# Batched A·Bᵀ kernel: loads moved to the Activation queue, stores gathered on the sync queue, landing waits moved to GpSimd, and the Activation loop unrolled with cumulative semaphore counts

A Trainium2 kernel in Tile, reviewed for correctness before it was run.

## The reference

~~~python
import numpy as np
def setup_inputs():
    batch, m, k, n = 16, 512, 512, 512
    return {
        "a": np.random.randn(batch, m, k).astype(np.float32),
        "b": np.random.randn(batch, n, k).astype(np.float32),
    }
def reference(a: np.ndarray, b: np.ndarray) -> np.ndarray:
    return np.matmul(a, b.transpose(0, 2, 1)).astype(np.float32)
import numpy as _np_drawn
_drawn = setup_inputs
def setup_inputs():
    _np_drawn.random.seed(41569602)
    return _drawn()
~~~

## The kernel before

This version passed the check below.

~~~python
from contextlib import ExitStack
import concourse.bass as bass
import concourse.tile as tile
from concourse import bass_utils, mybir
from concourse._compat import with_exitstack
from concourse.masks import make_identity
@with_exitstack
def kernel_body(
    ctx: ExitStack,
    tc: tile.TileContext,
    a: bass.AP,
    b: bass.AP,
    out: bass.AP,
):
    nc = tc.nc
    P = 128
    batch, M, K = a.shape
    _, N, _ = b.shape
    J = M // P
    KO = K // P
    HP = P // 2
    HK = K // 2
    pairs = batch // 2
    f32 = mybir.dt.float32
    bf16 = mybir.dt.bfloat16
    NL = 7
    NO = 7
    STORES = "SSSSOSOSOSSOOOOOO"
    SW = 5
    LATE = {11: (8, 9), 13: (10, 11), 15: (12, 13)}
    def sbuf(name, shape, dtype):
        return ctx.enter_context(nc.sbuf_tensor(name, shape, dtype))
    def sem(name):
        return tc.alloc_semaphore(name)
    with tc.tile_critical(no_gpsimd_drain=True):
        ident = sbuf("ident", [P, P], bf16)
        one = sbuf("one", [P, 1], f32)
        ld = sbuf("ld", [P, NL, 2 * J, K], f32)
        ha, wa, hb, wb = (
            sbuf(name, [P, 2 * J, HK], bf16) for name in ("ha", "wa", "hb", "wb")
        )
        ta = sbuf("ta", [P, KO, 2 * J * P], bf16)
        tb = sbuf("tb", [P, KO, 2 * J * P], bf16)
        ob = sbuf("ob", [P, NO, J, N], f32)
        tp = ctx.enter_context(nc.psum_tensor("tp", [P, 4, 2 * J, P], bf16))
        ps = ctx.enter_context(nc.psum_tensor("ps", [P, 4, N], f32))
        s_set = sem("s_set")
        s_ld = [sem(f"s_ld{i}") for i in range(NL)]
        s_st = [sem(f"s_st{i}") for i in range(SW)]
        s_go = sem("s_go")
        s_of = sem("s_of")
        s_cd = sem("s_cd")
        s_wa = sem("s_wa")
        s_wb = sem("s_wb")
        s_ca = sem("s_ca")
        s_cb = sem("s_cb")
        s_da = sem("s_da")
        s_ta = sem("s_ta")
        s_tb = sem("s_tb")
        s_ea = sem("s_ea")
        s_eb = sem("s_eb")
        s_mm = sem("s_mm")
        s_pv = sem("s_pv")
        s_out = sem("s_out")
        nc.gpsimd.memset(ident[:], 0.0).then_inc(s_set, 1)
        nc.gpsimd.wait_ge(s_set, 1)
        nc.gpsimd.affine_select(
            out=ident[:], in_=ident[:], compare_op=mybir.AluOpType.not_equal, fill=1.0,
            base=0, pattern=[[-1, P]], channel_multiplier=1,
        ).then_inc(s_set, 1)
        def load(n, engine=nc.sync):
            u, slot = n // 2, n % NL
            src = (a if n % 2 == 0 else b)[2 * u:2 * u + 2].rearrange(
                "e (p j) k -> (e p) j k", j=2 * J
            )
            if n >= NL:
                nc.sync.wait_ge(s_cd, n - NL + 2)
            engine.dma_start(ld[:, slot], src).then_inc(s_ld[slot], 16)
        def landed(n):
            if n < STORES.count("S"):
                return s_st[n % SW], 16 * (n // SW + 1)
            slot = (n - STORES.count("S") + 2) % NL
            return s_ld[slot], 16 * (len(range(slot, 2 * pairs, NL)) + 1 + (n - STORES.count("S") >= NL))
        def store(n):
            engine = nc.gpsimd if n < STORES.count("S") else nc.sync
            engine.wait_ge(s_out, n + 1)
            engine.dma_start(
                out[n].rearrange("(p j) n -> p j n", j=J), ob[:, n % NO]
            ).then_inc(landed(n)[0], 16)
        load(0)
        load(1, nc.scalar)
        for n in range(2, NL):
            load(n)
        for n in range(2 * pairs):
            nc.sync.wait_ge(s_ld[n % NL], 16 * (n // NL + 1)).then_inc(s_go, 1)
            if n > 0 and n + NL - 1 < 2 * pairs:
                load(n + NL - 1)
            for m in LATE.get(n, ()):
                store(m)
        store(batch - 2)
        n_st = n_of = 0
        nc.gpsimd.wait_ge(s_ld[0], 32)
        for what in STORES:
            if what == "S":
                store(n_st)
                n_st += 1
            else:
                nc.gpsimd.wait_ge(*landed(n_of)).then_inc(s_of, 1)
                n_of += 1
        def taker(engine):
            return lambda s, n: engine.wait_ge(s, n).then_inc(s, -n)
        dve = nc.vector.engine
        take = taker(nc.vector)
        nc.vector.nop().then_inc(s_eb, 2)
        nc.vector.nop().then_inc(s_da, 1)
        nc.vector.wait_ge(s_set, 2)
        with nc.Fori(0, pairs, engines=[dve]) as u:
            for x, (h, w, s_c, s_w) in enumerate(
                ((ha, wa, s_ca, s_wa), (hb, wb, s_cb, s_wb))
            ):
                src = ld[:, bass.ds((u * 2 + x) % NL, 1)].rearrange("p o j k -> p (o j) k")
                take(s_go, 1)
                if x == 0:
                    take(s_da, 1)
                nc.vector.tensor_copy(
                    out=h[:, :J, :], in_=src[:, :J, :HK]
                ).then_inc(s_cd, 1)
                nc.vector.tensor_copy(
                    out=h[:, J:, :], in_=src[:, J:, :HK]
                ).then_inc(s_c, 1)
                nc.vector.tensor_copy(out=w[:], in_=src[:, :, HK:]).then_inc(s_w, 1)
            for ko in range(KO):
                if ko == 0:
                    take(s_wa, 1)
                    take(s_da, 1)
                    nc.vector.tensor_copy(out=ha[:], in_=wa[:]).then_inc(s_ca, 1)
                take(s_tb, 1)
                if ko == 1:
                    take(s_wb, 1)
                    nc.vector.tensor_copy(out=hb[:], in_=wb[:]).then_inc(s_cb, 1)
                nc.vector.tensor_copy(
                    out=tb[:, ko, :],
                    in_=tp[:, 2 + ko % 2].rearrange("k j p -> k (j p)"),
                ).then_inc(s_eb, 1)
        act = nc.scalar.engine
        take = taker(nc.scalar)
        nc.scalar.nop().then_inc(s_ea, 2)
        nc.scalar.nop().then_inc(s_of, NO)
        nc.scalar.copy(out=one[:], in_=nc.const_aps.tensor(1.0, (P, 1), f32))
        with nc.Fori(0, pairs, engines=[act]) as u:
            for ko in range(KO):
                if ko < KO - 1:
                    nc.scalar.wait_ge(s_ta, ko + 1)
                else:
                    take(s_ta, KO)
                for e in range(2):
                    c = nc.scalar.copy(
                        out=ta[:, ko, e * J * P:(e + 1) * J * P].rearrange(
                            "k (j p h) -> k j p h", j=J, h=2
                        ),
                        in_=tp[:, ko % 2, :, e * HP:(e + 1) * HP].rearrange(
                            "k (h j) p -> k j p h", h=2
                        ),
                    )
                c.then_inc(s_ea, 1)
            for e in range(2):
                take(s_of, 1)
                dst = ob[:, bass.ds((u * 2 + e) % NO, 1)].rearrange("m o j n -> m (o j) n")
                for j in range(J):
                    if j < J - 1:
                        nc.scalar.wait_ge(s_mm, j + 1)
                    else:
                        take(s_mm, J)
                    c = nc.scalar.copy(
                        out=dst[:, j, :].rearrange("m (p j) -> m p j", j=2 * J),
                        in_=ps[:, j, :].rearrange("m (j p) -> m p j", j=2 * J),
                    )
                    if e == 0:
                        c.then_inc(s_pv, 1)
                    elif j in (0, J - 1):
                        c.then_inc(s_out, 1)
        pe = nc.tensor.engine
        take = taker(nc.tensor)
        with nc.Fori(0, pairs, engines=[pe]):
            with nc.Fori(0, 2, engines=[pe]):
                for x, (h, s_c, s_t, s_e) in enumerate(
                    ((ha, s_ca, s_ta, s_ea), (hb, s_cb, s_tb, s_eb))
                ):
                    take(s_c, 1)
                    for g in range(2):
                        take(s_e, 1)
                        for j in range(2 * J):
                            t = nc.tensor.transpose(
                                tp[:, 2 * x + g, j, :], h[:, j, g * P:(g + 1) * P], ident[:]
                            )
                            if x == 1 and g == 0 and j == 0:
                                t.then_inc(s_da, 1)
                        t.then_inc(s_t, 1)
            for e in range(2):
                for jj in range(0, J, 2):
                    if e == 1:
                        take(s_pv, 2)
                    for kk in range(0, KO, 2):
                        for j in (jj, jj + 1):
                            for ko in (kk, kk + 1):
                                if (e, jj, j) == (0, 0, 0) and ko >= 2:
                                    nc.tensor.wait_ge(s_ea, ko - 1)
                                    nc.tensor.wait_ge(s_eb, ko - 1)
                                t = nc.tensor.matmul(
                                    ps[:, j, :],
                                    ta[:, ko, (e * J + j) * P:(e * J + j + 1) * P],
                                    tb[:, ko, :].rearrange("k (j p) -> k j p", j=2 * J)[
                                        :, :, e * HP:(e + 1) * HP
                                    ],
                                    start=(ko == 0),
                                    stop=(ko == KO - 1),
                                )
                            if kk == KO - 2:
                                t.then_inc(s_mm, 1)
    with tc.tile_critical(sync_engine=act, no_gpsimd_drain=True):
        for n in range(batch - NO, batch - 1):
            nc.scalar.wait_ge(*landed(n))
    waits = nc.cur_bb.bb.instructions[-1]
    last = nc.sync.dma_start(
        out[batch - 1].rearrange("(p j) n -> p j n", j=J), ob[:, (batch - 1) % NO]
    )
    tc.add_manual_dep(
        last.ins,
        waits.name,
        mybir.DependencyInfo(mybir.DependencyClass.NoSync, mybir.DependencyReason.DATA),
        reason="order of issue",
    )
_INS = ['a', 'b']
_OUTS = [((16, 512, 512), 'float32')]
def kernel(**inputs):
    import numpy as _np
    import concourse.bacc as _bacc
    import concourse.tile as _tile
    from concourse import mybir as _mybir
    from concourse.bass_utils import run_bass_kernel_spmd as _run
    nc = _bacc.Bacc("TRN2", target_bir_lowering=False, num_devices=1)
    arrays, args = {}, []
    for name in _INS:
        a = _np.ascontiguousarray(inputs[name])
        if a.dtype.kind in "iu":
            a = a.astype(_np.int64)
        arrays[f"in_{name}_dram"] = a
        args.append(nc.dram_tensor(f"in_{name}_dram", a.shape, _mybir.dt.from_np(a.dtype), kind="ExternalInput").ap())
    for i, (shape, dtype) in enumerate(_OUTS):
        dt = _mybir.dt.from_np(_np.dtype(dtype))
        args.append(nc.dram_tensor(f"out_{i}_dram", shape, dt, kind="ExternalOutput").ap())
    with _tile.TileContext(nc) as tc:
        kernel_body(tc, *args)
    r = _run(nc, [arrays], core_ids=[0])
    got = tuple(r.results[0][f"out_{i}_dram"] for i in range(len(_OUTS)))
    return got[0]
~~~

## The change

The change simplifies how DMA work is divided among the queues. The Activation engine issues nearly all loads, refilling two slots per trip once that trip's A transposes are done. The sync queue issues all stores in order, and GpSimd only turns landed loads into `s_go` counts. The Activation loop becomes straight-line code, so waits on `s_ta` and `s_mm` use absolute counts, and each output buffer is guarded by its own store semaphore instead of a credit counter.

~~~diff
--- before.py
+++ after.py
@@ -24,11 +24,8 @@
     f32 = mybir.dt.float32
     bf16 = mybir.dt.bfloat16
     NL = 7
     NO = 7
-    STORES = "SSSSOSOSOSSOOOOOO"
-    SW = 5
-    LATE = {11: (8, 9), 13: (10, 11), 15: (12, 13)}
     def sbuf(name, shape, dtype):
         return ctx.enter_context(nc.sbuf_tensor(name, shape, dtype))
     def sem(name):
         return tc.alloc_semaphore(name)
@@ -45,12 +42,10 @@
         tp = ctx.enter_context(nc.psum_tensor("tp", [P, 4, 2 * J, P], bf16))
         ps = ctx.enter_context(nc.psum_tensor("ps", [P, 4, N], f32))
         s_set = sem("s_set")
         s_ld = [sem(f"s_ld{i}") for i in range(NL)]
-        s_st = [sem(f"s_st{i}") for i in range(SW)]
+        s_st = [sem(f"s_st{i}") for i in range(NO)]
         s_go = sem("s_go")
-        s_of = sem("s_of")
-        s_cd = sem("s_cd")
         s_wa = sem("s_wa")
         s_wb = sem("s_wb")
         s_ca = sem("s_ca")
         s_cb = sem("s_cb")
@@ -67,47 +62,30 @@
         nc.gpsimd.affine_select(
             out=ident[:], in_=ident[:], compare_op=mybir.AluOpType.not_equal, fill=1.0,
             base=0, pattern=[[-1, P]], channel_multiplier=1,
         ).then_inc(s_set, 1)
-        def load(n, engine=nc.sync):
+        def load(n, engine):
             u, slot = n // 2, n % NL
             src = (a if n % 2 == 0 else b)[2 * u:2 * u + 2].rearrange(
                 "e (p j) k -> (e p) j k", j=2 * J
             )
-            if n >= NL:
-                nc.sync.wait_ge(s_cd, n - NL + 2)
             engine.dma_start(ld[:, slot], src).then_inc(s_ld[slot], 16)
         def landed(n):
-            if n < STORES.count("S"):
-                return s_st[n % SW], 16 * (n // SW + 1)
-            slot = (n - STORES.count("S") + 2) % NL
-            return s_ld[slot], 16 * (len(range(slot, 2 * pairs, NL)) + 1 + (n - STORES.count("S") >= NL))
+            return s_st[n % NO], 16 * (n // NO + 1)
         def store(n):
-            engine = nc.gpsimd if n < STORES.count("S") else nc.sync
-            engine.wait_ge(s_out, n + 1)
-            engine.dma_start(
+            nc.sync.wait_ge(s_out, n + 1)
+            nc.sync.dma_start(
                 out[n].rearrange("(p j) n -> p j n", j=J), ob[:, n % NO]
             ).then_inc(landed(n)[0], 16)
-        load(0)
-        load(1, nc.scalar)
+        load(0, nc.scalar)
+        load(1, nc.sync)
         for n in range(2, NL):
-            load(n)
+            load(n, nc.scalar)
         for n in range(2 * pairs):
-            nc.sync.wait_ge(s_ld[n % NL], 16 * (n // NL + 1)).then_inc(s_go, 1)
-            if n > 0 and n + NL - 1 < 2 * pairs:
-                load(n + NL - 1)
-            for m in LATE.get(n, ()):
-                store(m)
-        store(batch - 2)
-        n_st = n_of = 0
-        nc.gpsimd.wait_ge(s_ld[0], 32)
-        for what in STORES:
-            if what == "S":
-                store(n_st)
-                n_st += 1
-            else:
-                nc.gpsimd.wait_ge(*landed(n_of)).then_inc(s_of, 1)
-                n_of += 1
+            nc.gpsimd.wait_ge(s_ld[n % NL], 16 * (n // NL + 1)).then_inc(s_go, 1)
+        nc.sync.wait_ge(s_ld[0], 32)
+        for n in range(batch - 1):
+            store(n)
         def taker(engine):
             return lambda s, n: engine.wait_ge(s, n).then_inc(s, -n)
         dve = nc.vector.engine
         take = taker(nc.vector)
@@ -121,11 +99,9 @@
                 src = ld[:, bass.ds((u * 2 + x) % NL, 1)].rearrange("p o j k -> p (o j) k")
                 take(s_go, 1)
                 if x == 0:
                     take(s_da, 1)
-                nc.vector.tensor_copy(
-                    out=h[:, :J, :], in_=src[:, :J, :HK]
-                ).then_inc(s_cd, 1)
+                nc.vector.tensor_copy(out=h[:, :J, :], in_=src[:, :J, :HK])
                 nc.vector.tensor_copy(
                     out=h[:, J:, :], in_=src[:, J:, :HK]
                 ).then_inc(s_c, 1)
                 nc.vector.tensor_copy(out=w[:], in_=src[:, :, HK:]).then_inc(s_w, 1)
@@ -142,18 +118,13 @@
                     out=tb[:, ko, :],
                     in_=tp[:, 2 + ko % 2].rearrange("k j p -> k (j p)"),
                 ).then_inc(s_eb, 1)
         act = nc.scalar.engine
-        take = taker(nc.scalar)
         nc.scalar.nop().then_inc(s_ea, 2)
-        nc.scalar.nop().then_inc(s_of, NO)
         nc.scalar.copy(out=one[:], in_=nc.const_aps.tensor(1.0, (P, 1), f32))
-        with nc.Fori(0, pairs, engines=[act]) as u:
+        for u in range(pairs):
             for ko in range(KO):
-                if ko < KO - 1:
-                    nc.scalar.wait_ge(s_ta, ko + 1)
-                else:
-                    take(s_ta, KO)
+                nc.scalar.wait_ge(s_ta, KO * u + ko + 1)
                 for e in range(2):
                     c = nc.scalar.copy(
                         out=ta[:, ko, e * J * P:(e + 1) * J * P].rearrange(
                             "k (j p h) -> k j p h", j=J, h=2
@@ -162,18 +133,19 @@
                             "k (h j) p -> k j p h", h=2
                         ),
                     )
                 c.then_inc(s_ea, 1)
+            for n in (2 * u + NL, 2 * u + NL + 1):
+                if n < 2 * pairs:
+                    load(n, nc.scalar)
             for e in range(2):
-                take(s_of, 1)
-                dst = ob[:, bass.ds((u * 2 + e) % NO, 1)].rearrange("m o j n -> m (o j) n")
+                n = 2 * u + e
+                if n >= NO:
+                    nc.scalar.wait_ge(*landed(n - NO))
                 for j in range(J):
-                    if j < J - 1:
-                        nc.scalar.wait_ge(s_mm, j + 1)
-                    else:
-                        take(s_mm, J)
+                    nc.scalar.wait_ge(s_mm, J * n + j + 1)
                     c = nc.scalar.copy(
-                        out=dst[:, j, :].rearrange("m (p j) -> m p j", j=2 * J),
+                        out=ob[:, n % NO, j, :].rearrange("m (p j) -> m p j", j=2 * J),
                         in_=ps[:, j, :].rearrange("m (j p) -> m p j", j=2 * J),
                     )
                     if e == 0:
                         c.then_inc(s_pv, 1)
~~~

## The check

The check is the build for the chip, then a run in the instruction-level simulator with its race detector on. The run must end, and the outputs must be finite and agree with the reference within bounds. The ways it can end:

A. it passes
B. a data race: two accesses to the same memory (SBUF, PSUM or DRAM) that nothing orders, a PSUM bank conflict among them
C. a semaphore race: a wait that different increments can meet, or an increment or clear that is not ordered with a wait and can change what the wait sees
D. deadlock or hang: instructions wait on each other for ever, whether the build finds the cycle, the simulator stops, or the run times out
E. NaN or inf turns up in an output or on the way
F. wrong values: finite, but they differ from the reference by more than the check allows
G. a read of memory that was never written or still holds another tile's data, or an access out of bounds
H. the build refuses the kernel: no space, an operand or instruction that the hardware rules do not allow, or a check of the builder such as low-precision accumulation
I. the chip stops the program with an error

## The review, before the run

**Refill of `ld` (highest risk).** `s_cd` is gone, so a refill is guarded only by the Activation wait `nc.scalar.wait_ge(s_ta, KO * u + ko + 1)` at ko=3, which is count 4u+4.
- Loads 2u+7 and 2u+8 go to slots 2u%7 and (2u+1)%7. Their previous occupants are loads 2u and 2u+1, both read by VectorE in trip u.
- The fourth `s_ta` of a trip comes from the second PE half, which first takes the second `s_ca`. That count is raised by `tensor_copy(out=ha[:], in_=wa[:])`.
- In VectorE program order this copy follows all six reads of `ld`, including the `wb` copy from the B slot. Both slots are therefore free.
- This relies on in-order completion within VectorE. The old `s_cd` guard relied on the same thing: load 7 waited for the first copy of load 1, which stood for the `w` copy of load 0.
- `s_ca` alternates strictly. Each raise needs an `s_da` that PE sends after its previous take, so a take cannot consume a wrong raise.

**Least trusted place.** `load(n, nc.scalar)` follows ScalarE copies, and its guard is a wait issued before those copies. `wait_ge` stands ahead of the load on the same queue, so the DMA cannot be issued before it passes. If the wait were folded into the copy, the DMA might overtake it. Nothing shown does that. The refill does not need those copies to have finished.

**Load coverage.** Loads 0–6 are issued up front. Trips 0 to 3 issue 7,8 / 9,10 / 11,12 / 13,14, and trip 4 issues 15. Every load is issued well before its consuming trip.

**`s_ld`.** GpSimd waits for 16, 32 and 48 in load order. Load n+7 follows that wait through `s_go`, VectorE, PE and ScalarE. The sync wait `wait_ge(s_ld[0], 32)` is not ordered before load 14's increment. However, load 14 cannot be issued until load 7 has landed, so only load 7 can bring the count to 32. The old GpSimd wait had the same property.

**`ob` reuse.** `if n >= NO: nc.scalar.wait_ge(*landed(n - NO))` matches `s_st[n % NO]` at 16·(n//7+1). `s_st[0]` serves stores 0, 7 and 14 with waits 16, 32 and 48. Store 7 needs `s_out` ≥ 8, which follows the wait for 16, so the increments do not mix. Stores 9–14 are awaited at the end, and stores 7 and 8 are awaited by outputs 14 and 15.

**`s_out`.** There are two raises per trip, at e=1 j=0 and j=3. The first covers the e=0 output by ScalarE order. Store n waits for n+1. The final store keeps its ordering after the critical section.

**Counts.** `s_ta` gets 4 raises per trip and `s_mm` gets 4 per e. The waits 4u+ko+1 and 4n+j+1 match exactly, ending at 32 and 64. PE never reads either one. `s_ea` and `s_pv` are unchanged, and each take still pairs with its raise.

**Deadlock.** Sync waits for load 7, which ScalarE issues in trip 0 before any evacuation or store wait. Output 7 in trip 3 waits for store 0, which needs only trip 0's `s_out`. Output 14 needs store 7, released in trip 3. There is no cycle.

**PSUM.** Trip u+1 matmuls follow ScalarE's first two `ta` copies of that trip, which follow the e=1 evacuation in ScalarE order. The e=1 matmuls still take `s_pv`. Each `ps` and `tp` index is one bank.

**Build.** No reference to `s_cd`, `s_of`, `STORES`, `SW` or `LATE` remains. All `load` calls pass an engine, and ScalarE no longer uses `take`. SBUF use is about 200 KiB per partition, as before. `ob[:, n % NO, j, :]` has the same layout as the old dynamic slice.

**Numerics.** The bf16 casts, the fp32 accumulation and the output permutation are untouched.

A 79%, B 9%, C 5%, D 3%, E 0.5%, F 1%, G 1%, H 1%, I 0.5%
Forecast: A

## The result

The version passed the check. It also gave the right result on a Trainium2 chip.

## An earlier try

An earlier version of this change failed with a semaphore race:

~~~text
SemaphoreRace: Activation (I-263) waits for semaphore $108 s_st0 >= 16, which can be met by SP (I-87) (incremented it to 16) and also by SP (I-97) (incremented it to 32): on hardware the wait may pass after either.
~~~

From that version to this one:

~~~diff
--- before.py
+++ after.py
@@ -25,8 +25,6 @@
     bf16 = mybir.dt.bfloat16
     NL = 7
     NO = 7
-    EARLY = 8
-    SW = 5
     def sbuf(name, shape, dtype):
         return ctx.enter_context(nc.sbuf_tensor(name, shape, dtype))
     def sem(name):
@@ -45,7 +43,7 @@
         ps = ctx.enter_context(nc.psum_tensor("ps", [P, 4, N], f32))
         s_set = sem("s_set")
         s_ld = [sem(f"s_ld{i}") for i in range(NL)]
-        s_st = [sem(f"s_st{i}") for i in range(SW)]
+        s_st = [sem(f"s_st{i}") for i in range(NO)]
         s_go = sem("s_go")
         s_wa = sem("s_wa")
         s_wb = sem("s_wb")
@@ -72,10 +70,7 @@
             )
             engine.dma_start(ld[:, slot], src).then_inc(s_ld[slot], 16)
         def landed(n):
-            if n < EARLY:
-                return s_st[n % SW], 16 * (n // SW + 1)
-            slot = (n - EARLY + 2) % NL
-            return s_ld[slot], 16 * (len(range(slot, 2 * pairs, NL)) + 1 + (n - EARLY >= NL))
+            return s_st[n % NO], 16 * (n // NO + 1)
         def store(n):
             nc.sync.wait_ge(s_out, n + 1)
             nc.sync.dma_start(
~~~

## Why

**Store semaphores.** The earlier try decides this place. It had `SW = 5`, so stores 0 and 5 both raised `s_st[0]`. The only wait on that semaphore for 16 was `landed(0)`, which ScalarE meets at output 7: trip u=3, e=1, where `n - NO` is 0. Store 5's own wait asks for `s_out` at 6, which trip 2 gives, and SP waits on no store, so store 5 could be in flight before that wait. The tool names increments to 16 and to 32, which are stores 0 and 5. The Trainium skill, "DMA: Bandwidth & Descriptors", says that early engine completions of a later DMA can fill the count of an earlier one.

Five semaphores had sufficed in the kernel before the change because GpSimd issued those stores and also waited on them. In `"SSSSOSOSOSSOOOOOO"` the first O, `landed(0)`, comes before the sixth S, which is store 5. Moving the wait to ScalarE and the stores to SP removed that order.

With `s_st[n % NO]`, the next store on a semaphore is n+7. It waits for `s_out` at n+8. ScalarE makes that raise after `nc.scalar.wait_ge(*landed(n - NO))` for output n+7, which is the wait for store n. Each wait is therefore passed before the next increment can be issued. Store 14 closes `s_st[0]` at 48, and the tail waits for it.

**Refill of `ld`.** Loads 2u+7 and 2u+8 follow the wait on `s_ta` for 4u+4. PE makes that raise in its second half, after the second `s_ca`, which comes from `tensor_copy(out=ha[:], in_=wa[:])`. That copy stands after all six reads of `ld` in VectorE order. Placed after the ko=1 wait (4u+2) instead, the refill would rest on the first `s_ca` alone. Nothing would then order the reads of the B slot before load 2u+8, a data race (not run).

**Load semaphores.** Load n+7 is issued only after GpSimd's wait for load n, through `s_go`, VectorE, PE and `s_ta`. The wait `nc.sync.wait_ge(s_ld[0], 32)` is not ordered before load 14. But load 14 follows the eighth `s_go`, hence the landing of load 7, so the count is already 32 before load 14 adds anything. Stores 0 and 5 had no such order.

**Cumulative counts.** The old loop subtracted with `take`; the new one never does. `KO * u + ko + 1` and `J * n + j + 1` match four raises per trip and four per output, ending at 32 and 64. Without the `KO * u` term, every `s_ta` wait from the second trip on would pass at once, and ScalarE could read `tp` while PE writes it (not run).

**Progress.** SP holds its stores until load 7 lands, and ScalarE issues load 7 in trip 0. The first wait of ScalarE on a store is at output 7, in trip 3. Beyond that hold, store 0 needs only the first `s_out` of trip 0.

**Not settled.** The step between the tries changed two things: the number of store semaphores, and the counting of stores 8 and later on `s_ld`. No run separates them. The tool reported one race. By the code, stores 1 and 6 and stores 2 and 7 shared a semaphore in the same way: their waits stand at outputs 8 and 9 in trip 4, while stores 6 and 7 are released in trip 3. No run shows those two, and whether stores 8 and later on `s_ld` raced was not tested. The refill also rests on VectorE finishing its reads in program order, which no run isolates.

## On a chip

This version gave the right result on a Trainium2 chip, so the chip run agrees with the simulator. It does not prove every timing: the `ld` refill rests on VectorE order in the code, and no run shown stresses that. On shared DMA semaphores, the DMA page of the skill reports stale reads on trn2 in one test program, so a single right chip result would not by itself have cleared the five-semaphore layout.

## The review in hindsight

The forecast was right. The deciding step was the one for `ob` reuse: "Store 7 needs `s_out` ≥ 8, which follows the wait for 16, so the increments do not mix." That is the order the earlier try lacked, where store 5's own wait asked for `s_out` at 6 and nothing tied it to the landing of store 0. The review worked it for `s_st[0]` alone and did not give the general form, store n+7 against output n+7, which covers all seven semaphores.

It also treated `s_ld[0]` correctly, seeing that the sync wait is unordered with load 14 and that load 7 must have landed first anyway.

What can be questioned is the ranking. The place named as least trusted was the DMA issue behind ScalarE copies, in case a wait were folded into a copy, and the review itself noted that nothing shown does that. The change also moved the store waits to another engine and altered the number of store semaphores. That pair of edits carried the more delicate count, and it is where the earlier try failed. The removed `STORES` string showed the old protection: wait and store interleaved on one queue.

## What to carry to other kernels

When a wait on a DMA semaphore moves to another engine, or the DMAs move to another queue, check again how many transfers share that semaphore. For each wait, find the next DMA that raises the same semaphore, and show either that it is issued after the wait has passed or that it is issued after the earlier DMA has landed. A semaphore count that was enough while one queue interleaved issues and waits can race once they are split. Matching the number of semaphores to the reuse distance of the buffer can let the buffer's own guard supply the order; check that the raise which releases the next transfer comes after that guard, as it does here.
